# A change to a kernel

A Trainium2 kernel in raw Bass. Each change is traced through the code before it is run; then its result is given, and at the end why.

## The inputs

From the reference program:

~~~python
D_MODEL = 1024
BATCH = 1
SEQ = 256
DEPTH = 1
CHUNK = 64
N_MEM = 256
NORM_EPS = 1e-6
SSD_WIDTH = D_MODEL
SSD_HEAD_DIM = 64
SSD_HEADS = SSD_WIDTH // SSD_HEAD_DIM
SSD_GROUPS = 4
SSD_STATE = 128
SSD_CONV = 4
SSD_CONV_DIM = SSD_WIDTH + 2 * SSD_GROUPS * SSD_STATE
LRU_WIDTH = D_MODEL
LRU_BLOCKS = 16
LRU_BLOCK_W = LRU_WIDTH // LRU_BLOCKS
LRU_CONV = 4
RG_C = 8.0
MIX_WIDTH = SSD_WIDTH + LRU_WIDTH
IN_PROJ = SSD_WIDTH + SSD_CONV_DIM + SSD_HEADS + 2 * LRU_WIDTH
X_HEADS = 4
X_HEAD_DIM = D_MODEL // X_HEADS
N_EXPERTS = 32
TOP_K = 4
D_FF = D_MODEL
SWIGLU_LIMIT = 7.0
SWIGLU_ALPHA = 1.702
MOE_BLOCK = 128
kernel_name = 'hybrid_ssd_rglru_memxattn_moe'
~~~

The reference program's inputs, by name, type and shape:

~~~text
x: float32 [1, 256, 1024]
mem: float32 [1, 256, 1024]
norm_mix: float32 [1, 1024]
w_in: float32 [1, 1024, 5136]
ssd_conv_w: float32 [1, 4, 2048]
ssd_conv_b: float32 [1, 2048]
ssd_dt_bias: float32 [1, 16]
ssd_a_log: float32 [1, 16]
ssd_d: float32 [1, 16]
ssd_norm: float32 [1, 1024]
lru_conv_w: float32 [1, 4, 1024]
lru_conv_b: float32 [1, 1024]
lru_wa: float32 [1, 16, 64, 64]
lru_ba: float32 [1, 1024]
lru_wx: float32 [1, 16, 64, 64]
lru_bx: float32 [1, 1024]
lru_lambda: float32 [1, 1024]
w_out: float32 [1, 2048, 1024]
norm_xattn: float32 [1, 1024]
norm_mem: float32 [1, 1024]
w_q: float32 [1, 1024, 1024]
w_kv: float32 [1, 1024, 2048]
w_o: float32 [1, 1024, 1024]
norm_moe: float32 [1, 1024]
w_router: float32 [1, 1024, 32]
b_router: float32 [1, 32]
w_gate_up: float32 [1, 32, 1024, 2048]
b_gate_up: float32 [1, 32, 2048]
w_down: float32 [1, 32, 1024, 1024]
b_down: float32 [1, 32, 1024]
norm_final: float32 [1024]
~~~

## The kernel

This version passes the check below. Parts that the changes do not touch are left out, as marked.

~~~python
from contextlib import ExitStack
import concourse.bass as bass
from concourse import mybir
F32 = mybir.dt.float32
F32R = mybir.dt.float32r
I32 = mybir.dt.int32
ALU = mybir.AluOpType
ACT = mybir.ActivationFunctionType
AX_X = mybir.AxisListType.X
P = 128
BANK = 512
D = 1024
S = 256
T = S // P
KT = D // P
EPS = 1e-6
HEADS = 16
# ... lines 18 to 22 left out
EXPERTS = 32
TOP_K = 4
SLOTS = 64
PAIRS = EXPERTS // 2
SPILLS = 16
# ... lines 28 to 30 left out
RING = 12
CHUNK_COLS = SLOT // KT
DENSE_RING = 3
WIDE = 4
UNITS = 3
# ... lines 36 to 47 left out
MISC_USES = ([("params", "dve")]
# ... lines 49 to 61 left out
MISC_AT = {name: n for n, (name, _) in enumerate(MISC_USES)}
def frees(who, name):
    return sum(e == who for _, e in MISC_USES[:MISC_AT[name] + 1])
def hybrid_trunk_kernel(nc, x, mem, norm_mix, w_in, ssd_conv_w, ssd_conv_b, ssd_dt_bias, ssd_a_log, ssd_d,
# ... lines 66 to 68 left out
    with ExitStack() as ctx:
        def sb(name, shape, dt=F32):
            return ctx.enter_context(nc.sbuf_tensor(name, shape, dt))
        def sem(name):
            return ctx.enter_context(nc.semaphore(name))
        with ExitStack() as early:
# ... lines 75 to 79 left out
            aT_hi, aT_lo = split("aT_hi", [P, KT, S]), split("aT_lo", [P, KT, S])
# ... lines 81 to 83 left out
        xbc = sb("xbc", [P, 16, S])
# ... lines 85 to 87 left out
        gain_row = sb("gain_row", [P, D])
# ... lines 89 to 91 left out
        before = sb("before", [P, P])
# ... lines 93 to 99 left out
        w_dt = sb("w_dt", [P, KT, HEADS])
        w_dt_hi, w_dt_lo = sb("w_dt_hi", [P, KT, HEADS], F32R), sb("w_dt_lo", [P, KT, HEADS], F32R)
        heads_bc = sb("heads_bc", [P, 3, HEADS])
        dtT = sb("dtT", [HEADS, S])
        d_col = sb("d_col", [P, KT])
        sp = sb("sp", [P, 8, 40])
        dt = sb("dt", [P, T, HEADS])
        dtA = sb("dtA", [P, T, HEADS])
        expA = sb("expA", [P, HEADS])
        lru_rate = sb("lru_rate", [P, KT])
        seg_bias = sb("seg_bias", [P, 3, HEADS])
# ... lines 111 to 113 left out
        lg = sb("lg", [P, T, EXPERTS])
        top8 = sb("top8", [P, T, 8])
        top_neg = sb("top_neg", [P, T])
        rest = sb("rest", [P, T, EXPERTS])
        sel = sb("sel", [P, T, EXPERTS])
        gsum = sb("gsum", [P, 2, T])
        rank_tab = sb("rank_tab", [P, T, EXPERTS + SPILLS + 2])
        gate_tab = sb("gate_tab", [P, T, EXPERTS + SPILLS + 2])
        spill_cols = sb("spill_cols", [EXPERTS, 8])
        one_hot = sb("one_hot", [EXPERTS, 2, SPILLS])
        rgT = sb("rgT", [EXPERTS, 2, S])
        spill_int = sb("spill_int", [1, SPILLS + 1], I32)
        tri = mask3[:, 0:P]
        ones = mask3[:, P:2 * P]
        def slot_view(n):
            return ring[:, n, :].rearrange("p (k s) -> p k s", k=KT)
        gg = slot_view(10)
        rb, ib = kT[:, :, :], v[:, :, :].rearrange("p t (k s) -> p (t k) s", s=S)
        xr, ab = xbc[:, 0:8, :], xbc[:, 8:16, :]
# ... lines 133 to 136 left out
        xsT, bcT = xbc[:, 0:8, :], xbc[:, 8:16, :]
        group_scale = xbc[:, 8:12, :]
        qT = xbc[:, 0:8, :]
        wr = junk[:, 0:KT * EXPERTS].rearrange("p (k e) -> p k e", k=KT)
        br = junk[:, KT * EXPERTS:(KT + 1) * EXPERTS]
        bd = scratch[:, 0:2048].rearrange("p (w j c) -> p w j c", w=2, j=KT)
# ... lines 143 to 149 left out
        put = scratch[:, 512:768]
        xsel = scratch[:, 768:1792].rearrange("p (k c) -> p k c", k=KT)
        g_sb, sig, u_sb = (scratch[:, 1792 + 512 * n:2304 + 512 * n] for n in range(3))
        act_sb = scratch[:, 3328:4352].rearrange("p (b c) -> p b c", b=2)
        actT = scratch[:, 4352:5376].rearrange("p (b j c) -> p b j c", b=2, j=4)
        y_sb = scratch[:, 5376:6400]
# ... lines 156 to 162 stand in the diff
        def misc_bank(name):
            return misc[:, MISC_AT[name] % 4, :]
# ... lines 165 to 172 stand in the diff
        half_used = sem("half_used")
        hi_made, lo_made = sem("hi_made"), sem("lo_made")
        norm_hi, dt_hi, dt_lo = sem("norm_hi"), sem("dt_hi"), sem("dt_lo")
        lru_hi, lru_split, ssd_hi, ssd_split, o_hi = (
            sem(n) for n in ("lru_hi", "lru_split", "ssd_hi", "ssd_split", "o_hi"))
        misc_filled = sem("misc_filled")
        misc_freed = {"dve": sem("misc_freed_dve"), "act": sem("misc_freed_act")}
        squared = {"dve": sem("squared_dve"), "act": sem("squared_act")}
        mean_made, root_made, rstd_made = sem("mean_made"), sem("root_made"), sem("rstd_made")
        normed = {"dve": sem("normed_dve"), "act": sem("normed_act")}
        dve_step = sem("dve_step")
        sp_step, sp_act = sem("sp_step"), sem("sp_act")
        dtA_made, seg_made, rate_made = sem("dtA_made"), sem("seg_made"), sem("rate_made")
        padded, pad_filled, tap_done, convolved = sem("padded"), sem("pad_filled"), sem("tap_done"), sem("convolved")
        wide_freed = sem("wide_freed")
        silu_made = sem("silu_made")
        decay_made, lru_poly, lru_root, lru_out = (sem(n) for n in ("decay_made", "lru_poly", "lru_root", "lru_out"))
        seg_exp, mt_made, power_made, ssd_root, ssd_out = (
            sem(n) for n in ("seg_exp", "mt_made", "power_made", "ssd_root", "ssd_out"))
        ssd_squares = sem("ssd_squares")
        h_added = sem("h_added")
        score_max, prob_exp, prob_made = sem("score_max"), sem("prob_exp"), sem("prob_made")
        logits_made, gate_exp, sel_made, spill_made, spill_filled, hot_made, tables_made = (
            sem(n) for n in ("logits_made", "gate_exp", "sel_made", "spill_made", "spill_filled", "hot_made",
                             "tables_made"))
        pick_made, pick_gate_made, picked, xsel_made = (
            sem(n) for n in ("pick_made", "pick_gate_made", "picked", "xsel_made"))
        g_made, sig_made, gu_freed, act_made = (sem(n) for n in ("g_made", "sig_made", "gu_freed", "act_made"))
        put_turned, put_made, act_turned, actT_made = (
            sem(n) for n in ("put_turned", "put_made", "act_turned", "actT_made"))
        y_made = {"dve": sem("y_made_dve"), "act": sem("y_made_act")}
        gated = sem("gated")
        combined = sem("combined")
        out_made, stored = sem("out_made"), sem("stored")
        def wait_misc_filled(eng, name):
            eng.wait_ge(misc_filled, MISC_AT[name] + 1)
        def wait_misc_free(pe, name):
            n = MISC_AT[name] - 4
            if n >= 0:
                name, who = MISC_USES[n]
                pe.wait_ge(misc_freed[who], frees(who, name))
        def slot_of(n):
            return n % RING
        def first(p):
            return isinstance(p, int) and p == 0
        def is_extra(p, n):
            return first(p) and RING <= n < RING + len(extra)
        def weights(p, n):
            return extra[n - RING] if is_extra(p, n) else ring[:, slot_of(n), :]
        def pair_landed(pe, p, n):
            if is_extra(p, n):
                pe.wait_ge(extra_landed[n - RING], 16)
                return
            slot = slot_of(n)
            fills = len(range(slot, DENSE, DENSE_RING)) if slot < DENSE_RING else 0
            if slot < len(extra) and not first(p):
                fills -= 1
            pe.wait_ge(ring_landed[slot], p * 32 + 16 * (fills + 1 + n // RING))
# ... lines 231 to 238 left out
        def _(sp_):
            def fill(slot, src):
                sp_.dma_start(slot_view(slot), src).then_inc(ring_landed[slot], 16)
            def rows(dst, at, src):
                sp_.dma_start(dst[at:at + src.shape[0], :], src).then_inc(params_landed, 16)
# ... lines 244 to 247 left out
            for at, w in ((BX, lru_bx), (LAM, lru_lambda), (SNORM, ssd_norm), (NMIX, norm_mix), (NX, norm_xattn),
                          (NMEM, norm_mem), (NMOE, norm_moe)):
                rows(rowsB, at - P, w[0].rearrange("(j p) -> j p", p=P))
            XR = 3 * D + HEADS
            def staged(c):
                sp_.wait_ge(lo_made, 2 * c + (2 - 2 * DENSE_RING))
# ... lines 254 to 260 stand in the diff
                for n in range(DENSE_RING):
                    staged(g * DENSE_RING + (8 + n))
                    fill((8 + n) % DENSE_RING, w_in_v[:, :, bass.ds(g * (DENSE_RING * CHUNK_COLS) + n * CHUNK_COLS,
                                                                    CHUNK_COLS)])
            rest_of_dense = ([w_kv_v[:, :, n * CHUNK_COLS:(n + 1) * CHUNK_COLS] for n in range(KV_CHUNKS)]
# ... lines 266 to 269 left out
            for c, src in enumerate(rest_of_dense, KV0):
                staged(c)
                fill(c % DENSE_RING, src)
            def expert_chunk(experts, n, dst, landed):
                if n < 2 * UP_CHUNKS:
                    e, c = experts[n // UP_CHUNKS], n % UP_CHUNKS
                    src = up_v[bass.ds(e, 1), c].rearrange("e p n -> p (e n)")
                else:
                    e, c = experts[n % 2], (n - 2 * UP_CHUNKS) // 2
                    dst = dst.rearrange("p (k n) -> p k n", k=2)
                    src = down_v[bass.ds(e, 1), c].rearrange("e p k n -> p (e k) n")
# ... lines 281 to 297 stand in the diff
                ring_chunk((0, 1), (DENSE + n) % DENSE_RING)
# ... lines 299 to 306 stand in the diff
            for n in range(RING + len(extra), PAIR_CHUNKS):
                used(sp_, 0, n - RING)
                ring_chunk((0, 1), n)
            def refill(p, experts, start=0):
# ... lines 311 to 319 stand in the diff
            sp_.wait_ge(tables_made, 1)
            spills = sp_.value_load(spill_int[0:1, SPILLS:SPILLS + 1], min_val=0, max_val=SPILLS // 2)
            with sp_.If(spills > 0):
                with sp_.Fori(0, spills) as j:
                    refill(j + PAIRS, [sp_.value_load(spill_int[0:1, bass.ds(j * 2 + b, 1)], min_val=0,
                                                      max_val=EXPERTS - 1) for b in range(2)])
            out_v = out[0].rearrange("(t p) d -> p t d", p=P)
            for t in range(T):
                for half in range(2):
                    at = slice(half * BANK, (half + 1) * BANK)
                    sp_.wait_ge(out_made, 2 * t + half + 1)
                    sp_.dma_start(out_v[:, t, at], xn[:, t, at]).then_inc(stored, 16)
            sp_.wait_ge(stored, 16 * 2 * T)
        @block.gpsimd
        def _(pool):
# ... lines 335 to 349 left out
                      allow_small_or_imprecise_dtypes=True).then_inc(consts_made, 1)
            pool.iota(spill_id[:, :], pattern=[[1, SPILLS]], base=0, channel_multiplier=0,
                      allow_small_or_imprecise_dtypes=True).then_inc(consts_made, 1)
            pool.iota(spill_base[:, :], pattern=[[SLOTS, SPILLS]], base=SLOTS, channel_multiplier=0,
                      allow_small_or_imprecise_dtypes=True).then_inc(consts_made, 1)
# ... lines 355 to 366 stand in the diff
                pool.tensor_tensor(w_lo[:, n % UNITS, :, :], slot_view(slot)[:, KH * half:KH * (half + 1), :],
                                   w_hi[:, n % UNITS, :, :], ALU.subtract).then_inc(lo_made, 1)
            ROUND = 2 * DENSE_RING
            with pool.Fori(0, 2 * DENSE // ROUND) as g:
                for n in range(ROUND):
                    make_lo(g * ROUND, n)
            for n in range(2 * DENSE % ROUND):
                make_lo(2 * DENSE // ROUND * ROUND, n)
# ... lines 375 to 380 stand in the diff
                return mem_sb, junk.rearrange("p (t d) -> p t d", t=T), mem_sb
            return h, xn, xn
        NORM_GAIN = {0: NMIX, 1: NMEM, 2: NX, 3: NMOE}
        def split_T(n):
            return (mT_hi, mT_lo) if n == 1 else (aT_hi, aT_lo)
        @block.scalar
        def _(act):
            h_v = x[0].rearrange("(t p) d -> p t d", p=P)
            act.dma_start(h[:, :, :], h_v).then_inc(x_landed, 16)
            act.dma_start(w_dt[:, :, :], w_in_v[:, :, 3 * D:3 * D + HEADS]).then_inc(heads_landed, 16)
            for n, w in enumerate((ssd_dt_bias, ssd_a_log, ssd_d)):
                act.dma_start(heads_bc[:, n, :], w[0:1, :].broadcast_to([P, HEADS])).then_inc(heads_landed, 16)
# ... lines 393 to 396 left out
            def norm_squares(n):
                src, sq, dst = norm_stage(n)
                for half in range(2):
                    if n >= 2:
                        act.wait_ge(h_added, 4 * (n - 2) + 2 * half + 1)
                    at = slice(half * BANK, (half + 1) * BANK)
# ... lines 403 to 415 left out
            def norm_turned(n):
                for b in range(4):
                    wait_misc_filled(act, f"norm{n}_{b}")
                    bank = misc_bank(f"norm{n}_{b}")
# ... lines 420 to 425 left out
            def make_hi(end):
                for u in range(units[0], end):
                    c, half = u // 2, u % 2
                    old = u - UNITS
                    if old >= 0:
                        act.wait_ge(half_used if old % 2 == 0 else chunk_used, old // 2 + 1)
                    act.wait_ge(ring_landed[c % DENSE_RING], 16 * (c // DENSE_RING + 1))
                    act.activation(w_hi[:, u % UNITS, :, :],
                                   slot_view(c % DENSE_RING)[:, KH * half:KH * (half + 1), :], ACT.Copy)\
                        .then_inc(hi_made, 1)
                units[0] = max(units[0], end)
            def bank_of(c):
                return wide[:, c % WIDE, :].rearrange("p (j s) -> p j s", j=2)
            def leave(c, dst, func, done):
                make_hi(2 * c + 5)
                act.wait_ge(chunk_used, c + 1)
                act.activation(dst, bank_of(c), func).then_inc(done, 1)
                if c not in (7, 19):
                    make_hi(2 * c + 6)
            act.wait_ge(consts_made, 5)
            act.wait_ge(x_landed, 16)
# ... lines 447 to 468 stand in the diff
                if c == 5:
                    norm_scale(1)
                j = 2 * (c - 4)
                leave(c, gg[:, j:j + 2, :], ACT.Gelu_apprx_tanh, wide_freed)
            norm_turned(1)
            for j in range(KT):
                wait_misc_filled(act, f"lru{j}")
                bank = misc_bank(f"lru{j}")
                act.activation(rb[:, j, :], bank[:, 0:S], ACT.Sigmoid, bias=par[:, BA + j:BA + j + 1])
                act.activation(ib[:, j, :], bank[:, S:2 * S], ACT.Sigmoid, bias=par[:, BX + j:BX + j + 1])\
                    .then_inc(misc_freed["act"], 1)
            act.wait_ge(rate_made, 1)
            act.wait_ge(misc_freed["act"], frees("act", "lru7"))
            for j in range(KT):
                if j in (0, 3, 6):
                    make_hi(2 * 8 + 4 + j // 3)
                act.activation(ab[:, j, :], rb[:, j, :], ACT.Exp, scale=lru_rate[:, j:j + 1])
# ... lines 486 to 488 left out
            make_hi(2 * 9 + 6)
# ... lines 490 to 494 left out
            def silu(n):
                act.wait_ge(convolved, 4 + n + 1)
                act.activation(xbc[:, 2 * n:2 * n + 2, :], xbc[:, 2 * n:2 * n + 2, :], ACT.Silu).then_inc(silu_made, 1)
# ... lines 498 to 502 left out
            make_hi(2 * 20 + 5)
            act.wait_ge(seg_made, 1 + 1)
            act.activation(mt[:, 0, :, :], mt[:, 0, :, :], ACT.Exp).then_inc(seg_exp, 1)
            for q in range(KV_CHUNKS):
                if q == 0:
                    act.wait_ge(lru_out, 1)
                    act.activation(aT_hi[:, :, :], gg, ACT.Copy).then_inc(lru_hi, 1)
                dst = kT[:, 2 * q:2 * q + 2, :] if q < 4 else v[:, :, (q - 4) * CHUNK_COLS:(q - 3) * CHUNK_COLS]
                leave(KV0 + q, dst, ACT.Copy, wide_freed)
                if q + 1 < 8:
                    act.wait_ge(seg_made, q + 3)
                    act.activation(mt[:, (q + 1) % 2, :, :], mt[:, (q + 1) % 2, :, :], ACT.Exp).then_inc(seg_exp, 1)
# ... lines 515 to 517 left out
            for half in range(2):
                make_hi(2 * OUT0 + 6 + 2 * half)
                at = slice(KH * half, KH * (half + 1))
                act.wait_ge(ssd_out, half + 1)
                act.activation(mT_hi[:, at, :], zs[:, at, :], ACT.Copy).then_inc(ssd_hi, 1)
            make_hi(2 * Q0 + 2)
# ... lines 524 to 531 left out
            def prob_exps(hd):
# ... lines 533 to 538 left out
                last.then_inc(misc_freed["act"], 1)
# ... lines 540 to 544 left out
            def copy_out(name, dst):
                wait_misc_filled(act, name)
                act.activation(dst, misc_bank(name).rearrange("p (j s) -> p j s", j=2), ACT.Copy)\
                    .then_inc(misc_freed["act"], 1)
# ... lines 549 to 570 left out
            for b in (1, 3):
# ... lines 572 to 577 left out
                last.then_inc(misc_freed["act"], 1)
            for t in range(T):
                act.wait_ge(logits_made, t + 1)
                act.activation(rest[:, t, :], lg[:, t, :], ACT.Exp, bias=top_neg[:, t:t + 1]).then_inc(gate_exp, 1)
            preload(ACT.Sigmoid)
            def experts(p):
# ... lines 584 to 600 left out
            act.wait_ge(tables_made, 1)
            spills = act.value_load(spill_int[0:1, SPILLS:SPILLS + 1], min_val=0, max_val=SPILLS // 2)
# ... lines 603 to 606 left out
            for t in range(T):
                act.wait_ge(combined, spills + (PAIRS - 1 + t + 1))
# ... lines 609 to 613 left out
        def _(pe):
            def norm_turn(n):
# ... lines 616 to 618 left out
                for b in range(4):
                    name = f"norm{n}_{b}"
                    wait_misc_free(pe, name)
                    for j in range(2):
                        k = 2 * b + j
                        for t in range(T):
                            last = pe.transpose(misc_bank(name)[:, j * S + t * P:j * S + (t + 1) * P],
                                                dst[:, t, k * P:(k + 1) * P], ident[:, :])
                    last.then_inc(misc_filled, 1)
            def split_product(c, half, src, product, needs):
                u = 2 * c + half
                if needs:
                    pe.wait_ge(misc_freed["dve"], frees("dve", needs[half]))
                hi, lo = w_hi[:, u % UNITS, :, :], w_lo[:, u % UNITS, :, :]
# ... lines 633 to 640 left out
            def project_T(c, src, needs=None):
                def product(k, w, acts, first, last_pass):
                    for j in range(2):
                        last = pe.matmul(wide[:, c % WIDE, j * S:(j + 1) * S], w[:, j * P:(j + 1) * P], acts[:, k, :],
                                         start=(first and k == 0 and j == 0), stop=(last_pass and k == KT - 1),
                                         skip_group_check=True)
                    return last
                for half in range(2):
                    split_product(c, half, src, product, needs)
            def project_v(c, src):
                def product(k, w, acts, first, last_pass):
                    for t in range(T):
                        last = pe.matmul(wide[:, c % WIDE, t * S:(t + 1) * S], acts[:, k, t * P:(t + 1) * P], w,
                                         start=(first and k == 0 and t == 0), stop=(last_pass and k == KT - 1),
# ... lines 655 to 658 left out
            def project_rows(c, src, n, first_half, last_half, needs=None):
                def product(k, w, acts, first, last_pass):
                    at = n % 2 * CHUNK_COLS
                    for t in range(T):
                        last = pe.matmul(wide[:, 2 * t + n // 2, at:at + CHUNK_COLS], acts[:, k, t * P:(t + 1) * P], w,
                                         start=(first_half and n % 2 == 0 and first and k == 0),
                                         stop=(last_half and last_pass and k == KT - 1), skip_group_check=True)
                    return last
                for half in range(2):
                    split_product(c, half, src, product, needs)
            x_T, mem_T = (aT_hi, aT_lo), (mT_hi, mT_lo)
            lru_T, ssd_T, o_T = (aT_hi, aT_lo), (mT_hi, mT_lo), (mT_hi, mT_lo)
            pe.wait_ge(consts_made, CONSTS)
            pe.wait_ge(params_landed, 16 * 12)
            bank = misc_bank("params")
# ... lines 674 to 692 stand in the diff
                        last = pe.transpose(misc_bank("dt")[:, t * HEADS:(t + 1) * HEADS], dtT[:, t * P:(t + 1) * P],
                                            ident[0:HEADS, 0:HEADS])
                    last.then_inc(misc_filled, 1)
            for s in range(WIDE):
                pe.wait_ge(pad_filled, s + 1)
                in_chunk(1, s)
            wait_misc_free(pe, "cumsum")
            pe.wait_ge(dtA_made, 1)
            bank = misc_bank("cumsum")
            for t in range(T):
                pe.matmul(bank[:, t * HEADS:(t + 1) * HEADS], tri, dtA[:, t, :], start=True, stop=True)
            pe.matmul(bank[:, 2 * HEADS:3 * HEADS], ones, dtA[:, 0, :], start=True, stop=True).then_inc(misc_filled, 1)
# ... lines 705 to 707 left out
            for j in range(KT):
                wait_misc_free(pe, f"lru{j}")
                bank = misc_bank(f"lru{j}")
                for w in range(2):
                    last = pe.matmul(bank[:, w * S:(w + 1) * S], bd[:, w, j, :], xr[:, j, :], start=True, stop=True)
                last.then_inc(misc_filled, 1)
            for s in range(WIDE):
                pe.wait_ge(wide_freed, s + 1)
                in_chunk(2, s)
            for s in range(WIDE):
                pe.wait_ge(wide_freed, 4 + s + 1)
                in_chunk(3, s)
            for s in range(WIDE):
# ... lines 721 to 723 left out
            pe.wait_ge(misc_freed["dve"], frees("dve", "norm1_3"))
            project_T(KV0, mem_T)
            pe.wait_ge(silu_made, 4)
            for t in range(T):
                for half in range(2):
                    name = f"xdt{2 * t + half}"
                    wait_misc_free(pe, name)
                    for j in range(4):
                        last = pe.transpose(misc_bank(name)[:, j * P:(j + 1) * P],
                                            xsT[:, 4 * half + j, t * P:(t + 1) * P], ident[:, :])
                    last.then_inc(misc_filled, 1)
            def decay_rows(q):
                name = f"rows{q}"
                wait_misc_free(pe, name)
                for hh in range(2):
                    for t in range(T):
                        at = hh * S + t * P
                        last = pe.matmul(misc_bank(name)[:, at:at + P],
                                         dtA[:, t, 2 * q + hh:2 * q + hh + 1].broadcast_to([P, P]), tri,
                                         start=True, stop=True)
                last.then_inc(misc_filled, 1)
            def ssd_heads(q):
# ... lines 746 to 755 left out
                last.then_inc(misc_filled, 1)
            decay_rows(0)
            pe.wait_ge(silu_made, 8)
            for g in range(GROUPS):
# ... lines 760 to 762 left out
                pe.matmul(bank[:, S:S + P], bcT[:, g, P:S], bcT[:, GROUPS + g, P:S], start=True, stop=True)\
                    .then_inc(misc_filled, 1)
# ... lines 765 to 775 left out
            for n in range(2):
# ... lines 777 to 783 left out
                last.then_inc(misc_filled, 1)
# ... lines 785 to 792 left out
            def q_chunk(c):
                project_T(Q0 + c, x_T, ("norm2_1", "norm2_3") if c == 0 else None)
            def score(hd):
# ... lines 796 to 798 left out
                for t in range(T):
                    for k in range(2):
                        last = pe.matmul(misc_bank(name)[:, t * S:(t + 1) * S], qT[:, 2 * hd + k, t * P:(t + 1) * P],
                                         kT[:, 2 * hd + k, :], start=(k == 0), stop=(k == 1))
                last.then_inc(misc_filled, 1)
            def prob_turn(hd):
# ... lines 805 to 807 left out
                for m in range(T):
                    for t in range(T):
                        at = m * S + t * P
                        last = pe.transpose(misc_bank(name)[:, at:at + P], prob[:, hd, t, m * P:(m + 1) * P], ident[:, :])
                last.then_inc(misc_filled, 1)
            def attend(hd):
                name = f"o{hd}"
                wait_misc_free(pe, name)
                pe.wait_ge(misc_freed["act"], frees("act", f"probT{hd}"))
                for d in range(2):
                    for m in range(T):
                        at = (2 * hd + d) * P
                        last = pe.matmul(misc_bank(name)[:, d * S:(d + 1) * S], v[:, m, at:at + P], probT[:, hd, m, :],
                                         start=(m == 0), stop=(m == 1))
                last.then_inc(misc_filled, 1)
# ... lines 823 to 839 left out
            for n in range(4):
                project_rows(O0 + n, o_T, n, True, True, ("o1", "o3") if n == 0 else None)
            def start_sum(half):
                pe.wait_ge(h_added, 4 * T - 2 + 2 * half)
                for t in range(T):
# ... lines 845 to 854 stand in the diff
                    last = pe.matmul(misc_bank("logits")[:, t * EXPERTS:(t + 1) * EXPERTS], xT[:, k, t * P:(t + 1) * P],
                                     wr[:, k, :], start=(k == 0), stop=(k == KT - 1))
            last.then_inc(misc_filled, 1)
            wait_misc_free(pe, "rank")
            pe.wait_ge(sel_made, T)
            bank = misc_bank("rank")
            pe.matmul(bank[:, 0:EXPERTS], before[:, :], sel[:, 0, :], start=True, stop=True)
            pe.matmul(bank[:, EXPERTS:2 * EXPERTS], ones, sel[:, 0, :], start=True, stop=False)
            pe.matmul(bank[:, EXPERTS:2 * EXPERTS], before[:, :], sel[:, 1, :], start=False, stop=True)
            for t in range(T):
# ... lines 865 to 871 stand in the diff
                    for t in range(T):
                        last = pe.matmul(pair_ps[1][:, k * P:(k + 1) * P], xn[:, t, k * P:(k + 1) * P],
                                         pick[:, t, :], start=(t == 0), stop=(t == T - 1))
                last.then_inc(picked, 1)
            def combine(t):
# ... lines 877 to 881 left out
            def up_bias(p, b):
                ps = pair_ps[b]
                pe.wait_ge(bias_landed[b], p * 32 + 32)
                for n in range(2):
                    for half in range(2):
                        at = half * D + n * BANK
                        pe.matmul(ps[SLOTS * half:SLOTS * (half + 1), n * BANK:(n + 1) * BANK],
                                  ones[32 * b:32 * b + 1, 0:SLOTS], bias_up[32 * b:32 * b + 1, at:at + BANK],
                                  start=True, stop=False, skip_group_check=True)
            def gate_up(p, b):
                ps = pair_ps[b]
                for k in range(UP_CHUNKS):
                    chunk = UP_CHUNKS * b + k
                    pair_landed(pe, p, chunk)
                    for n in range(2):
                        for half in range(2):
                            at = half * D + n * BANK
# ... lines 899 to 914 left out
            def experts(p):
# ... lines 916 to 941 left out
                last.then_inc(bias_used, 1)
# ... lines 943 to 976 left out
            pe.wait_ge(tables_made, 1)
            with pe.Fori(1, PAIRS) as p:
                experts(p)
            spills = pe.value_load(spill_int[0:1, SPILLS:SPILLS + 1], min_val=0, max_val=SPILLS // 2)
# ... lines 981 to 983 left out
            pe.wait_ge(y_made["act"], spills + PAIRS)
            pe.wait_ge(y_made["dve"], spills + PAIRS)
            pe.wait_ge(put_made, spills + PAIRS)
# ... lines 987 to 989 left out
        def _(dve):
# ... lines 991 to 1015 left out
            def norm_turned(n):
                hi, lo = split_T(n)
                for b in range(4):
# ... lines 1019 to 1025 left out
                    last.then_inc(misc_freed["dve"], 1)
            def freed(ins):
                ins.then_inc(misc_freed["dve"], 1)
# ... lines 1029 to 1032 left out
            dve.wait_ge(misc_freed["dve"], 1)
            norm_turned(0)
            dve.wait_ge(dt_hi, 1)
            dve.tensor_tensor(w_dt_lo[:, :, :], w_dt[:, :, :], w_dt_hi[:, :, :], ALU.subtract).then_inc(dt_lo, 1)
            wait_misc_filled(dve, "dtT")
            freed(dve.tensor_copy(dtT[:, :], misc_bank("dtT")[0:HEADS, 0:S]))
# ... lines 1039 to 1045 left out
            dve.wait_ge(misc_freed["dve"], frees("dve", "dt"))
            dve.scalar_tensor_tensor(out=sp[:, 1, :], in0=sp[:, 0, :], scalar=-1.0, in1=sp[:, 0, :], op0=ALU.mult,
                                     op1=ALU.min).then_inc(sp_step, 1)
            dve.wait_ge(sp_act, 1)
            dve.tensor_scalar(sp[:, 3, :], sp[:, 2, :], 1.0, None, ALU.add).then_inc(sp_step, 1)
            dve.wait_ge(sp_step, 2)
# ... lines 1052 to 1055 left out
            dve.wait_ge(sp_act, 3)
# ... lines 1057 to 1061 left out
            dve.tensor_scalar(lru_rate[:, :], sp[:, 5, 32:40], -RG_C, None, ALU.mult).then_inc(rate_made, 1)
# ... lines 1063 to 1093 left out
            dve.tensor_copy(seg_bias[:, 1, :], bank[:, 2 * HEADS:3 * HEADS]).then_inc(dve_step, 1)
            steps[0] += 1
            dve.tensor_scalar(seg_bias[:, 0, :], bank[:, 0:HEADS], -1.0, None, ALU.mult)
            dve.tensor_scalar(seg_bias[:, 2, :], bank[:, HEADS:2 * HEADS], -1.0, None, ALU.mult).then_inc(misc_freed["dve"], 1)
            dve.wait_ge(misc_freed["dve"], frees("dve", "cumsum"))
# ... lines 1099 to 1103 left out
            dve.wait_ge(misc_filled, MISC_AT["norm0_3"] + 1)
# ... lines 1105 to 1124 left out
            def exponents(q):
# ... lines 1126 to 1139 left out
                last.then_inc(misc_freed["dve"], 1)
            def exponents_done(q):
                dve.wait_ge(misc_freed["dve"], frees("dve", f"rows{q}"))
                dve.tensor_copy(sp[:, 0, q:q + 1], seg_bias[:, 0, 0:1]).then_inc(seg_made, 1)
# ... lines 1144 to 1149 left out
            dve.wait_ge(misc_freed["dve"], frees("dve", "cb3"))
            for q in range(8):
                if q == 1:
                    dve.wait_ge(lru_hi, 1)
                    dve.tensor_tensor(aT_lo[:, :, :], gg, aT_hi[:, :, :], ALU.subtract).then_inc(lru_split, 1)
# ... lines 1155 to 1166 left out
                dve.wait_ge(misc_freed["dve"], frees("dve", name))
                step(dve.tensor_tensor(zs[:, q, :], zs[:, q, :], xs, ALU.mult))
                dve.tensor_tensor(xs, zs[:, q, :], zs[:, q, :], ALU.mult).then_inc(ssd_squares, 1)
            for n in range(2):
                name = f"power{n}"
                wait_misc_filled(dve, name)
                last = dve.tensor_scalar(group_scale[:, 2 * n:2 * n + 2, :],
                                         misc_bank(name).rearrange("p (g s) -> p g s", g=2), 1.0 / 256, EPS,
                                         ALU.mult, ALU.add)
                freed(last)
            dve.wait_ge(misc_freed["dve"], frees("dve", "power1"))
            dve.tensor_copy(sp[:, 0, 0:1], seg_bias[:, 0, 0:1]).then_inc(power_made, 1)
# ... lines 1179 to 1186 left out
            for half in range(2):
                at = slice(KH * half, KH * (half + 1))
                dve.wait_ge(ssd_hi, half + 1)
                dve.tensor_tensor(mT_lo[:, at, :], zs[:, at, :], mT_hi[:, at, :], ALU.subtract).then_inc(ssd_split, 1)
            def add_to_h(n, last_chunk):
                for half in range(2):
                    dve.wait_ge(chunk_used, last_chunk - 2 + 2 * half)
                    at = slice(half * BANK, (half + 1) * BANK)
# ... lines 1195 to 1203 left out
            def attended(hd):
                dve.wait_ge(o_hi, hd + 1)
                at = slice(2 * hd, 2 * hd + 2)
                freed(dve.tensor_tensor(mT_lo[:, at, :], misc_bank(f"o{hd}").rearrange("p (j s) -> p j s", j=2),
                                        mT_hi[:, at, :], ALU.subtract))
            for hd in range(X_HEADS):
# ... lines 1210 to 1213 left out
                step(dve.tensor_reduce(soft[:, hd, 0, :], misc_bank(name).rearrange("p (t m) -> p t m", t=T), AX_X, ALU.max))
                dve.tensor_scalar(soft[:, hd, 1, :], soft[:, hd, 0, :], -X_SCALE, None, ALU.mult).then_inc(score_max, 1)
                dve.wait_ge(misc_freed["act"], frees("act", name))
# ... lines 1217 to 1223 left out
            norm(3)
            for b in (0, 2):
                wait_misc_filled(dve, f"norm3_{b}")
                bank = misc_bank(f"norm3_{b}")
                for j in range(2):
                    k = 2 * b + j
# ... lines 1230 to 1236 stand in the diff
            freed(last)
            dve.wait_ge(misc_freed["dve"], frees("dve", "logits"))
            for t in range(T):
                step(dve.max(top8[:, t, :], lg[:, t, :]))
            for t in range(T):
                dve.tensor_scalar(top_neg[:, t:t + 1], top8[:, t, 0:1], -1.0, None, ALU.mult).then_inc(logits_made, 1)
# ... lines 1243 to 1255 left out
            bank = misc_bank("rank")
            for t in range(T):
                step(dve.scalar_tensor_tensor(out=rank_tab[:, t, 0:EXPERTS], in0=sel[:, t, :], scalar=-4096.0,
                                              in1=bank[:, t * EXPERTS:(t + 1) * EXPERTS], op0=ALU.mult, op1=ALU.add))
            step(dve.tensor_scalar(rank_tab[:, :, 0:EXPERTS], rank_tab[:, :, 0:EXPERTS], 4096.0, None, ALU.add))
            freed(dve.tensor_copy(spill_cols[:, 0:1], bank[0:EXPERTS, 2 * EXPERTS:2 * EXPERTS + 1]))
            dve.wait_ge(misc_freed["dve"], frees("dve", "rank"))
            for t in range(T):
                last = dve.tensor_scalar(gate_tab[:, t, 0:EXPERTS], rest[:, t, :], gsum[:, 1, t:t + 1], None, ALU.mult)
            step(last)
            def make_pick(p):
                for t in range(T):
                    for b in range(2):
                        at = slice(SLOTS * b, SLOTS * (b + 1))
                        last = dve.tensor_scalar(pick[:, t, at], slot_id[:, at], rank_tab[:, t, bass.ds(p * 2 + b, 1)],
                                                 None, ALU.is_equal)
                last.then_inc(pick_made, 1)
            def make_pick_gate(p):
                for t in range(T):
                    for b in range(2):
                        at = slice(SLOTS * b, SLOTS * (b + 1))
                        last = dve.tensor_scalar(pick_gate[:, t, at], slot_id[:, at],
                                                 rank_tab[:, t, bass.ds(p * 2 + b, 1)],
                                                 gate_tab[:, t, bass.ds(p * 2 + b, 1)], ALU.is_equal, ALU.mult)
                last.then_inc(pick_gate_made, 1)
            def take_xsel(p):
                dve.wait_ge(picked, p + 1)
                dve.tensor_tensor(xsel, pair_ps[1].rearrange("p (k c) -> p k c", k=KT),
                                  par[:, NMOE:NMOE + KT].unsqueeze(2).broadcast_to([P, KT, P]), ALU.mult)\
# ... lines 1285 to 1297 left out
            def experts(p):
# ... lines 1299 to 1313 left out
            experts(0)
# ... lines 1315 to 1317 left out
            step(dve.tensor_copy(spill_cols[:, 5:6], sums[0:EXPERTS, 0:1]))
            dve.tensor_scalar(spill_int[:, SPILLS:SPILLS + 1], sums[0:1, 1:2], 0.5, 0.25, ALU.mult, ALU.add)
            step(dve.tensor_tensor(spill_cols[:, 6:7], spill_cols[:, 5:6], spill_cols[:, 4:5], ALU.add))
            step(dve.tensor_scalar(spill_cols[:, 7:8], spill_cols[:, 5:6], float(SLOTS), None, ALU.mult))
            step(dve.tensor_scalar(one_hot[:, 0, :], spill_id[0:EXPERTS, :], spill_cols[:, 5:6], None, ALU.is_ge))
            dve.scalar_tensor_tensor(out=one_hot[:, 1, :], in0=spill_id[0:EXPERTS, :], scalar=spill_cols[:, 6:7],
                                     in1=one_hot[:, 0, :], op0=ALU.is_lt, op1=ALU.mult)
            dve.tensor_scalar(rgT[:, 0, :], turned[0:EXPERTS, 0:S], spill_cols[:, 7:8], None, ALU.add)
            dve.tensor_copy(rgT[:, 1, :], turned[0:EXPERTS, S:2 * S]).then_inc(hot_made, 1)
            n0, n1 = EXPERTS, EXPERTS + SPILLS
# ... lines 1328 to 1330 left out
            for t in range(T):
                dve.tensor_tensor(rank_tab[:, t, n0:n1], sums[:, t * SPILLS:(t + 1) * SPILLS], spill_base[:, :],
                                  ALU.subtract)
                dve.tensor_copy(gate_tab[:, t, n0:n1], sums[:, (2 + t) * SPILLS:(3 + t) * SPILLS])
            dve.tensor_copy(spill_int[:, 0:SPILLS], sums[0:1, 4 * SPILLS:5 * SPILLS]).then_inc(tables_made, 1)
            dve.wait_ge(tables_made, 1)
            with dve.Fori(1, PAIRS) as p:
                experts(p)
            spills = dve.value_load(spill_int[0:1, SPILLS:SPILLS + 1], min_val=0, max_val=SPILLS // 2)
# ... lines 1340 to 1346 stand in the diff
                    .then_inc(mean_made, 1)
                dve.wait_ge(root_made, 4 + t + 1)
                dve.reciprocal(stats[:, 4, 5, t:t + 1], stats[:, 4, 4, t:t + 1]).then_inc(rstd_made, 1)
                dve.wait_ge(rstd_made, 4 + t + 1)
                for half in range(2):
                    at = slice(half * BANK, (half + 1) * BANK)
                    dve.scalar_tensor_tensor(out=xn[:, t, at], in0=wide[:, 2 * t + half, :],
                                             scalar=stats[:, 4, 5, t:t + 1], in1=gain_row[:, at], op0=ALU.mult,
                                             op1=ALU.mult).then_inc(out_made, 1)
_INS = ['x', 'mem', 'norm_mix', 'w_in', 'ssd_conv_w', 'ssd_conv_b', 'ssd_dt_bias', 'ssd_a_log', 'ssd_d', 'ssd_norm',
        'lru_conv_w', 'lru_conv_b', 'lru_wa', 'lru_ba', 'lru_wx', 'lru_bx', 'lru_lambda', 'w_out',
        'norm_xattn', 'norm_mem', 'w_q', 'w_kv', 'w_o', 'norm_moe', 'w_router', 'b_router',
        'w_gate_up', 'b_gate_up', 'w_down', 'b_down', 'norm_final']
_OUTS = [((1, 256, 1024), 'float32')]
def kernel(**inputs):
# ... lines 1362 to 1371 left out
    for i, (shape, dtype) in enumerate(_OUTS):
# ... lines 1373 to 1378 left out
~~~

## The check

Each version is built for the chip and then run in the instruction-level simulator with its race detector on. The run must end, and the outputs must be finite and agree with the reference within bounds. A version can fail by a data race, a semaphore race, a deadlock, NaN or inf, wrong values, a read of memory that it has not written, or a refusal by the build. The simulator fills memory that was never written with NaN and refuses most reads of bytes that still belong to an earlier tile.

## Change 1, to the kernel above

~~~diff
--- before.py
+++ after.py
@@ -156,7 +156,7 @@
         bias_up = kT[:, :, :].rearrange("p k s -> p (k s)")
         bias_down = junk[:, D:2 * D]
         extra = [v[:, :, :].rearrange("p t d -> p (t d)"), xbc[:, 0:8, :].rearrange("p k s -> p (k s)"),
-                 xbc[:, 8:16, :].rearrange("p k s -> p (k s)")]
+                 xbc[:, 8:16, :].rearrange("p k s -> p (k s)"), h[:, :, :].rearrange("p t d -> p (t d)")]
         wide = ctx.enter_context(nc.psum_tensor("wide", [P, 4, BANK], F32))
         misc = ctx.enter_context(nc.psum_tensor("misc", [P, 4, BANK], F32))
         pair_ps = [misc[:, 2 * n:2 * n + 2, :].rearrange("p b n -> p (b n)") for n in range(2)]
@@ -165,8 +165,8 @@
         consts_made = sem("consts_made")
         x_landed, mem_landed = sem("x_landed"), sem("mem_landed")
         params_landed, heads_landed, gates_landed = sem("params_landed"), sem("heads_landed"), sem("gates_landed")
-        router_landed = sem("router_landed")
-        extra_landed = [sem(f"extra_landed{n}") for n in range(3)]
+        router_landed, gain_landed = sem("router_landed"), sem("gain_landed")
+        extra_landed = [sem(f"extra_landed{n}") for n in range(4)]
         ring_landed = [sem(f"ring_landed{n}") for n in range(RING)]
         bias_landed, bias_used = [sem(f"bias_landed{n}") for n in range(2)], sem("bias_used")
         chunk_used = sem("chunk_used")
@@ -254,7 +254,7 @@
             for c in range(8):
                 if c >= DENSE_RING:
                     staged(c)
-                if c == DENSE_RING:
+                if c == 5:
                     sp_.dma_start(mem_sb, mem[0].rearrange("(t p) d -> p t d", p=P)).then_inc(mem_landed, 16)
                 fill(c % DENSE_RING, w_in_v[:, :, XR + c * CHUNK_COLS:XR + (c + 1) * CHUNK_COLS])
             with sp_.Fori(0, 4) as g:
@@ -281,17 +281,12 @@
                 sp_.dma_start(dst, src).then_inc(landed, 16)
             def ring_chunk(experts, n):
                 expert_chunk(experts, n, ring[:, slot_of(n), :], ring_landed[slot_of(n)])
-            def bias_chunk(experts):
-                for b, e in enumerate(experts):
-                    row = slice(32 * b, 32 * b + 1)
-                    sp_.dma_start(bias_up[row, :], b_gate_up[0, bass.ds(e, 1), :]).then_inc(bias_landed[b], 16)
-                    sp_.dma_start(bias_down[row, :], b_down[0, bass.ds(e, 1), :]).then_inc(bias_landed[b], 16)
             sp_.wait_ge(lru_split, 1)
             sp_.wait_ge(chunk_used, O0)
             for n in (10, 11, 8, 9):
                 ring_chunk((0, 1), n)
             sp_.wait_ge(chunk_used, O0 + 1)
-            for n in range(len(extra)):
+            for n in range(3):
                 expert_chunk((0, 1), RING + n, extra[n], extra_landed[n])
             for n in range(DENSE_RING):
                 staged(DENSE + n)
@@ -299,8 +294,8 @@
             sp_.wait_ge(chunk_used, DENSE)
             for n in range(DENSE_RING, 8):
                 ring_chunk((0, 1), n)
-            sp_.wait_ge(misc_filled, MISC_AT["logits"] + 1)
-            bias_chunk((0, 1))
+            sp_.wait_ge(misc_filled, MISC_AT["norm3_0"] + 1)
+            expert_chunk((0, 1), RING + 3, extra[3], extra_landed[3])
             for n in range(len(extra)):
                 used(sp_, 0, n)
                 ring_chunk((2, 3), n)
@@ -311,9 +306,6 @@
                 for n in range(start, PAIR_CHUNKS):
                     used(sp_, p - 1, n + RING) if n < RING else used(sp_, p, n - RING)
                     ring_chunk(experts, n)
-                    if n == start:
-                        sp_.wait_ge(bias_used, p)
-                        bias_chunk(experts)
             refill(1, (2, 3), len(extra))
             with sp_.Fori(2, PAIRS) as p:
                 refill(p, (p * 2, p * 2 + 1))
@@ -355,12 +347,11 @@
             pool.iota(part_id[:, :], pattern=[[0, 1]], base=0, channel_multiplier=1,
                       allow_small_or_imprecise_dtypes=True).then_inc(consts_made, 1)
             pool.memset(xpad[:, :, :, 0:3], 0.0).then_inc(padded, 1)
+            pool.wait_ge(ring_landed[0], 16)
             for w, src in enumerate((lru_wa, lru_wx)):
                 blocks = src[0].rearrange("(j b) i o -> b i j o", b=2)
                 for b in range(2):
                     pool.dma_start(bd[64 * b:64 * b + 64, w, :, 64 * b:64 * b + 64], blocks[b]).then_inc(gates_landed, 16)
-            pool.dma_start(gain_row[:, :], norm_final.rearrange("(a d) -> a d", a=1).broadcast_to([P, D]))\
-                .then_inc(router_landed, 16)
             def make_lo(u, n):
                 pool.wait_ge(hi_made, u + (n + 1))
                 slot, half = n // 2, n % 2
@@ -375,6 +366,25 @@
             pool.wait_ge(ssd_split, 2)
             pool.dma_start(wr, w_router[0].rearrange("(k p) e -> p k e", p=P)).then_inc(router_landed, 16)
             pool.dma_start(br, b_router[0:1, :].broadcast_to([P, EXPERTS])).then_inc(router_landed, 16)
+            pool.dma_start(gain_row[:, :], norm_final.rearrange("(a d) -> a d", a=1).broadcast_to([P, D]))\
+                .then_inc(gain_landed, 16)
+            def load_biases(experts):
+                for b, e in enumerate(experts):
+                    row = slice(32 * b, 32 * b + 1)
+                    pool.dma_start(bias_up[row, :], b_gate_up[0, bass.ds(e, 1), :]).then_inc(bias_landed[b], 16)
+                    pool.dma_start(bias_down[row, :], b_down[0, bass.ds(e, 1), :]).then_inc(bias_landed[b], 16)
+            pool.wait_ge(misc_filled, MISC_AT["logits"] + 1)
+            load_biases((0, 1))
+            with pool.Fori(1, PAIRS) as p:
+                pool.wait_ge(bias_used, p)
+                load_biases((p * 2, p * 2 + 1))
+            pool.wait_ge(tables_made, 1)
+            spills = pool.value_load(spill_int[0:1, SPILLS:SPILLS + 1], min_val=0, max_val=SPILLS // 2)
+            with pool.If(spills > 0):
+                with pool.Fori(0, spills) as j:
+                    pool.wait_ge(bias_used, j + PAIRS)
+                    load_biases([pool.value_load(spill_int[0:1, bass.ds(j * 2 + b, 1)], min_val=0,
+                                                 max_val=EXPERTS - 1) for b in range(2)])
         CONSTS = 13
         def norm_stage(n):
             if n == 1:
@@ -447,22 +457,24 @@
             norm(0)
             act.wait_ge(misc_freed["dve"], 1)
             norm_turned(0)
+            make_hi(2)
             act.wait_ge(heads_landed, 64)
             act.activation(w_dt_hi[:, :, :], w_dt[:, :, :], ACT.Copy).then_inc(dt_hi, 1)
-            make_hi(UNITS)
-            act.wait_ge(sp_step, 1)
-            act.activation(sp[:, 2, :], sp[:, 1, :], ACT.Exp).then_inc(sp_act, 1)
-            act.activation(expA[:, :], heads_bc[:, 1, :], ACT.Exp).then_inc(sp_act, 1)
-            act.wait_ge(sp_step, 2)
-            act.activation(sp[:, 4, :], sp[:, 3, :], ACT.Ln).then_inc(sp_act, 1)
             make_hi(UNITS + 1)
             def pad_copy(c, n):
+                make_hi(2 * c + 5)
                 if n >= 2:
                     act.wait_ge(convolved, n - 1)
                 leave(c, xpad[:, n % 2, :, 3:3 + S], ACT.Copy, pad_filled)
             act.wait_ge(padded, 1)
             for c in range(4):
                 pad_copy(c, c)
+                if c == 0:
+                    act.wait_ge(sp_step, 1)
+                    act.activation(sp[:, 2, :], sp[:, 1, :], ACT.Exp).then_inc(sp_act, 1)
+                    act.activation(expA[:, :], heads_bc[:, 1, :], ACT.Exp).then_inc(sp_act, 1)
+                    act.wait_ge(sp_step, 2)
+                    act.activation(sp[:, 4, :], sp[:, 3, :], ACT.Ln).then_inc(sp_act, 1)
             act.wait_ge(mem_landed, 16)
             norm_squares(1)
             for c in range(4, 8):
@@ -674,19 +686,19 @@
             pe.transpose(bank[:, 0:P], rowsA[:, :], ident[:, :])
             pe.transpose(bank[:, P:PAR], rowsB[:, :], ident[0:PAR - P, 0:PAR - P]).then_inc(misc_filled, 1)
             norm_turn(0)
-            wait_misc_free(pe, "dtT")
-            pe.wait_ge(misc_freed["dve"], frees("dve", "norm0_3"))
-            pe.wait_ge(dt_lo, 1)
-            for k in range(KT):
-                for n, (a, w) in enumerate(((aT_hi, w_dt_hi), (aT_lo, w_dt_hi), (aT_hi, w_dt_lo))):
-                    last = pe.matmul(misc_bank("dtT")[0:HEADS, 0:S], w[:, k, :], a[:, k, :],
-                                     start=(k == 0 and n == 0), stop=(k == KT - 1 and n == 2))
-            last.then_inc(misc_filled, 1)
             def in_chunk(g, s):
-                project_T(g * WIDE + s, x_T)
+                project_T(g * WIDE + s, x_T, ("norm0_1", "norm0_3") if g == 0 and s == 0 else None)
             for s in range(WIDE):
                 in_chunk(0, s)
                 if s == 0:
+                    wait_misc_free(pe, "dtT")
+                    pe.wait_ge(dt_lo, 1)
+                    for k in range(KT):
+                        for n, (a, w) in enumerate(((aT_hi, w_dt_hi), (aT_lo, w_dt_hi), (aT_hi, w_dt_lo))):
+                            last = pe.matmul(misc_bank("dtT")[0:HEADS, 0:S], w[:, k, :], a[:, k, :],
+                                             start=(k == 0 and n == 0), stop=(k == KT - 1 and n == 2))
+                    last.then_inc(misc_filled, 1)
+                if s == 1:
                     wait_misc_free(pe, "dt")
                     pe.wait_ge(misc_freed["dve"], frees("dve", "dtT"))
                     for t in range(T):
@@ -845,10 +857,11 @@
                     pe.matmul(wide[:, 2 * t + half, :], ident[:, :], h[:, t, half * BANK:(half + 1) * BANK], start=True,
                               stop=False, skip_group_check=True)
             start_sum(0)
+            start_sum(1)
             norm_turn(3)
             pe.wait_ge(misc_freed["dve"], frees("dve", "norm3_3"))
             pe.wait_ge(misc_freed["act"], frees("act", "norm3_3"))
-            pe.wait_ge(router_landed, 48)
+            pe.wait_ge(router_landed, 32)
             wait_misc_free(pe, "logits")
             for t in range(T):
                 for k in range(KT):
@@ -865,7 +878,6 @@
                 last = pe.matmul(bank[0:EXPERTS, 2 * EXPERTS:2 * EXPERTS + 1], sel[:, t, :], ones[:, 0:1],
                                  start=(t == 0), stop=(t == 1))
             last.then_inc(misc_filled, 1)
-            start_sum(1)
             def gather(p):
                 pe.wait_ge(pick_made, p + 1)
                 for k in range(KT):
@@ -1230,7 +1242,7 @@
                     last = dve.tensor_scalar(xT[:, k, :], bank[:, j * S:(j + 1) * S], par[:, NMOE + k:NMOE + k + 1],
                                              None, ALU.mult)
                 last.then_inc(misc_freed["dve"], 1)
-            dve.wait_ge(router_landed, 48)
+            dve.wait_ge(router_landed, 32)
             wait_misc_filled(dve, "logits")
             for t in range(T):
                 last = dve.tensor_tensor(lg[:, t, :], misc_bank("logits")[:, t * EXPERTS:(t + 1) * EXPERTS], br, ALU.add)
@@ -1340,7 +1352,7 @@
             with dve.If(spills > 0):
                 with dve.Fori(0, spills) as j:
                     experts(j + PAIRS)
-            dve.wait_ge(router_landed, 48)
+            dve.wait_ge(gain_landed, 16)
             for t in range(T):
                 dve.wait_ge(squared["act"], 8 + t + 1)
                 dve.tensor_scalar(stats[:, 4, 3, t:t + 1], stats[:, 4, 0, t:t + 1], 1.0 / D, EPS, ALU.mult, ALU.add)\
~~~

### Trace

1. Hunks in order.
 - `extra` gains a fourth entry, a view of `h`; `extra_landed` grows to 4; `gain_landed` is new.
 - SP: the `mem_sb` load moves from c==3 to c==5.
 - SP: `bias_chunk` is removed, the first extras loop becomes `range(3)`, and `extra[3]` loads after `norm3_0`.
 - Pool: the `bd` DMAs wait on `ring_landed[0]`; `gain_row` loads late; `load_biases` runs per pair and per spill trip.
 - ACT: `make_hi(2)` precedes `w_dt_hi`; the `sp` exponentials move behind `pad_copy(0)`; `pad_copy` makes units before its `convolved` wait.
 - PE: the `dtT` matmuls move behind chunk 0 and the `dt` transposes behind chunk 1; chunk 0 gets `needs`; `start_sum(1)` moves before `norm_turn(3)`.
 - `router_landed` waits drop from 48 to 32; the last DVE stage waits on `gain_landed`.

2. Does `extra[3]` overwrite `h` while it is still read? SP waits `misc_filled >= MISC_AT["norm3_0"] + 1`. PE increments that after the four `norm3_0` transposes, which follow both `start_sum` calls in program order. The Trainium skill's TensorE page says matmuls start and complete in program order, so the PE reads of `h` are finished. With `start_sum(1)` in its old place this would have been a race; the move removes it. The other readers are the squares and scaling of norm 3, whose source is `h` (`return h, xn, xn`). The transposes read `xn`, their product. The normed waits of `norm_turn` are in left-out lines 616-618, ahead of `for b in range(4)`, so their exact counts cannot be shown. Later consumers use `xn`, `xT` and `wide`; the final scaling reads `wide[:, 2 * t + half, :]`. No printed reader of `h` follows.

3. Is `start_sum(1)` early for banks 1 and 3 of `wide`? It waits `h_added >= 4*2 - 2 + 2 = 8`. Each of the two residual additions gives 4 increments, so 8 means the last half of the second is complete and its reads of banks 1 and 3 are over. `norm_turn(3)`, logits and rank write `misc`, not `wide`, so the opened groups keep their bits until `combine`. The order is closed by the value 8.

4. Do the chunk counts still agree? `SLOT` is 8*256 = 2048 columns, and `h` gives T*D = 2*1024 = 2048. An expert has 8 up chunks and 4 down chunks, so a pair has 24.
 - Pair 0: chunks 0-11 use the ring, 12-15 the extras, 16-23 slots 4-11. Chunk 15 is below 16, so it is an up chunk (expert 1, c = 7) and takes no `k=2` rearrangement.
 - Slot 3 receives chunk 3 of pair 0 (16), then chunk 3 of pair 1 (32), then chunk 15 of pair 1 (48).
 - `pair_landed` for p=1, n=3: fills = 0 - 1, so 32 + 16*(-1+1+0) = 32. For n=15: 32 + 16 = 48. For p=2, n=3: 64, the fourth fill.
 - Slot 0 has its dense fills counted and the same subtraction as before.
 `refill(1, (2, 3), len(extra))` starts at 4, after the loop that filled 0-3. Its first wait is `used(sp_, 0, 16)`, the previous chunk of slot 4. The sums match.

5. Can the bias loads on Pool race or stall? Pair 0 waits on `logits`, the same gate SP had. `bias_up` lies in `kT`, and `bias_down` in `junk[:, 1024:2048]`, clear of `wr` (0:256) and `br` (256:288). Trip p=1 waits `bias_used >= 1`; p=8 waits 8; p=15 waits 15; spill trip j waits j+16. Each load adds 32 per `bias_landed[b]`, and PE waits `p * 32 + 32`, so both DMAs of that b are complete; the next pair's pair of DMAs cannot be in flight yet. Pool reads `spill_int` only after `tables_made`, whose increment is on DVE's final write to it. SP no longer needs `bias_used`, which removes a stall rather than an order. DMAs from GpSimd to SBUF are legal.

6. Does the late Pool tail block something? All `make_lo` units and both router loads precede it. `wr` and `br` give 32, matching PE and DVE. `gain_row` has its own buffer, is read only by the last scaling in printed lines, and `gain_landed` reaches 16. The wait on `ring_landed[0] >= 16` is met by SP's first fill, which has no staged wait, so Pool cannot stick there.

7. Does ACT now wait in a ring with PE? By hand:
 - ACT makes units 0, 1 once slot 0 lands, then `dt_hi`, then unit 2, then unit 3 on `half_used >= 1`.
 - PE chunk 0 half 0 waits for `norm0_1`, which ACT and DVE supplied, and for hi/lo unit 0. So `half_used` reaches 1, then `chunk_used` 1 with unit 1.
 - `pad_copy(0)`: unit 4 on `chunk_used >= 1`; copy; unit 5 on `half_used >= 2`, that is chunk 1 half 0.
 - PE first runs `dtT`, needing `dt_lo`; DVE needs only `dt_hi`, already given. Chunk 1 half 0 uses unit 2. Unit 5 gets through.
 - ACT waits `sp_step >= 1`. PE finishes chunk 1 with unit 3, then `dt` on DVE's `dtT` copy; DVE then steps. `sp_act` 1, `sp_step` 2 and `sp_act` 3 alternate as before.
 - `pad_copy(1)`: unit 6 on `chunk_used >= 2`; unit 7 on `half_used >= 3`, chunk 2 half 0 with unit 4.
 No cycle appears here.

8. Does the early `make_hi` in `pad_copy` depend on `convolved`? For c=2 it needs `chunk_used >= 3`; chunk 2 uses units 4, 5, made. For c=3 it needs `chunk_used >= 4`, with units 6, 7 made, and `ring_landed[2] >= 32` from fill 5, staged at `lo_made >= 6`. In general unit 2c+4 needs chunk c used, which `leave` waits for anyway. The overwrite of `xpad` still follows its `convolved` wait. Later calls lie in left-out lines; the same dependence holds.

9. Does chunk 0 see all of `aT`? `needs[half]` is `norm0_1` for k 0-3 and `norm0_3` for k 4-7. DVE's low parts follow ACT's high parts. The `dtT` matmuls come after both waits on PE; `wait_misc_free` covers bank 5 % 4 = 1, and misc fills keep their order: norm0, `dtT`, `dt`.

10. Does the later memory load starve anyone? It is issued after `staged(5)`, `lo_made >= 6`, reached with units 0-5, all made by the end of `pad_copy(0)`. ACT waits `mem_landed` after `pad_copy(3)`. DVE's own place for that norm is left out, but units 0-5 need only softplus-free work from it.

11. Weighing: no fault found. The riskiest access is the expert chunk written over `h`, closed by `sp_.wait_ge(misc_filled, MISC_AT["norm3_0"] + 1)` together with `start_sum(1)` ahead of `norm_turn(3)`. The residual doubt lies in unprinted readers and a possible hang in the reordered start. The forecast is a pass.

Verdict before the run: it passes the check (chance of passing: 84 in 100).

### Result

The version passed the check.

## Why change 1 passed

A near version deadlocked:

~~~text
DeadlockException: Deadlock detected!
simulate(): machine quiescent with 54 timeline(s) still parked — deadlock:
  core 0 I-1690: parked on SemWait { wait: SyncWait { sync_type: semaphore, id: 129, ant_name: Some("hi_made"), wait_mode: sem_ge_imm, wait_value: Some(4), wait_reg: None }, receive_overhead_ns: 29 }
  core 0 I-1708: parked on DeviceAc
~~~

From that version to this one:

~~~diff
--- before.py
+++ after.py
@@ -461,12 +461,7 @@
             act.wait_ge(heads_landed, 64)
             act.activation(w_dt_hi[:, :, :], w_dt[:, :, :], ACT.Copy).then_inc(dt_hi, 1)
-            make_hi(UNITS)
-            act.wait_ge(sp_step, 1)
-            act.activation(sp[:, 2, :], sp[:, 1, :], ACT.Exp).then_inc(sp_act, 1)
-            act.activation(expA[:, :], heads_bc[:, 1, :], ACT.Exp).then_inc(sp_act, 1)
-            act.wait_ge(sp_step, 2)
-            act.activation(sp[:, 4, :], sp[:, 3, :], ACT.Ln).then_inc(sp_act, 1)
             make_hi(UNITS + 1)
             def pad_copy(c, n):
+                make_hi(2 * c + 5)
                 if n >= 2:
                     act.wait_ge(convolved, n - 1)
@@ -475,4 +470,10 @@
             for c in range(4):
                 pad_copy(c, c)
+                if c == 0:
+                    act.wait_ge(sp_step, 1)
+                    act.activation(sp[:, 2, :], sp[:, 1, :], ACT.Exp).then_inc(sp_act, 1)
+                    act.activation(expA[:, :], heads_bc[:, 1, :], ACT.Exp).then_inc(sp_act, 1)
+                    act.wait_ge(sp_step, 2)
+                    act.activation(sp[:, 4, :], sp[:, 3, :], ACT.Ln).then_inc(sp_act, 1)
             act.wait_ge(mem_landed, 16)
             norm_squares(1)
~~~

The easiest place to break is the start of the ACT stream, now that PE runs chunk 0 before the `dtT` matmuls and chunk 1 before the `dt` transposes. DVE's first `sp_step` comes after its wait on `frees("dve", "dt")`, so it needs PE's `dt` transposes, which stand under `if s == 1`, after all of chunk 1. Chunk 1 needs units 2 and 3.

In the near version ACT did `make_hi(UNITS)`, units 0 to 2, then `act.wait_ge(sp_step, 1)`, and only afterwards `make_hi(UNITS + 1)`, which makes unit 3. So ACT waited for DVE, DVE for PE's `dt`, and PE for unit 3, which ACT had not reached. The message fits: a wait on `hi_made` for 4, the count unit 3 would bring. It names no engine; the waiter is likely PE, whose wait on `hi_made` for unit 3, in chunk 1 half 1, asks for 4.

Here `make_hi(UNITS + 1)` comes before the `sp_step` wait, which now sits after `pad_copy(0)`. Unit 3 needs only `half_used >= 1`, from chunk 0, so chunk 1 can finish and `dt` follows. The rule is in the code: on one in-order stream, a wait must not precede the work its signaller needs.

On a chip. No chip run of this version is shown, and a pass in the simulator leaves that open.

The trace in hindsight. The forecast was right. Step 7 decided it: it put units 3, 4 and 5 ahead of ACT's `sp_step` wait and let chunk 1 finish before `dt`, the order the near version lacked. The run settles its doubt about a hang in the reordered start.

No call of `pad_copy` after `pad_copy(c, c)` is printed, so step 8's "the same dependence holds" is not shown for later calls.

Steps 2, 8 and 10 rest partly on left-out lines: the normed waits, the bodies of DVE's norm, and other readers of `h`. The pass supports them in the simulator only. Recounted and right: 2048 columns, 24 chunks, waits 32 and 48 for slot 3, and `h_added` 8.

To carry over. When matrix work that feeds another engine's signal is moved behind later chunks, list the units those chunks need and check that the engine making them does so before its own wait on that signal.
